# A change to a kernel

A Trainium2 kernel in raw Bass. Each change is traced through the code before it is run; then its result is given, and at the end why.

## The inputs

From the reference program:

~~~python
D_MODEL = 1024
BATCH = 1
SEQ = 512
DEPTH = 2
N_MIXERS = 2
N_POOL_LAYERS = (DEPTH + N_MIXERS - 1) // N_MIXERS
N_MLA_LAYERS = DEPTH // N_MIXERS
EXPAND = 2
POOL_WIDTH = EXPAND * D_MODEL
POOL_WINDOWS = (2, 4, 8, 16)
N_POOL_GROUPS = len(POOL_WINDOWS)
POOL_GROUP = POOL_WIDTH // N_POOL_GROUPS
N_HEADS = 16
QK_NOPE_DIM = 128
QK_ROPE_DIM = 64
QK_HEAD_DIM = QK_NOPE_DIM + QK_ROPE_DIM
V_HEAD_DIM = 128
Q_LORA_RANK = 384
KV_LORA_RANK = 256
MLA_WIDTH = N_HEADS * V_HEAD_DIM
MLA_IN_WIDTH = Q_LORA_RANK + KV_LORA_RANK + QK_ROPE_DIM + MLA_WIDTH
ROPE_THETA = 10000.0
Q_BLOCK = 128
EPS = 1e-6
DEPTH_2 = 1
ATT_PATTERNS = ((128, 1), (512, 4), (2048, 16))
ATT_GROUPS = len(ATT_PATTERNS)
ATT_HEADS = 8
ATT_HEAD_DIM = 64
ATT_WIDTH = ATT_HEADS * ATT_HEAD_DIM
ATT_BLOCK = 128
RWKV_WIDTH = D_MODEL
RWKV_HEAD_DIM = 64
RWKV_HEADS = RWKV_WIDTH // RWKV_HEAD_DIM
DECAY_LORA = 64
AAA_LORA = 64
GATE_LORA = 160
D_FF = 2816
CONV_WIDTH = 3
N_BRANCHES = 2
RMS_EPS = 1e-6
def setup_inputs(seed=0):
    out = dict(first_inputs(seed))
    for name, value in second_inputs(seed + 1).items():
        if name != "x":
            out[name + "_2"] = value
    return out
def setup_inputs(seed=0):
    import zlib
    import numpy as np
    out = dict(_drawn_inputs(seed))
    spreads = {}
    factors = {'pool_norm': 3.812,
     'pool_scale': 6.007,
     'mla_norm': 8.0,
     'mla_q_norm': 8.0,
     'mla_kv_norm': 8.0,
     'b_ada_2': 2.833,
     'norm1_w_2': 6.232,
     'b_gate_2': 8.0,
     'w2_2': 173.986,
     'a0_2': 8.0,
     'k_k_2': 200.0,
     'k_a_2': 8.0,
     'lnx_w_2': 200.0,
     'lnx_b_2': 200.0,
     'norm2_w_2': 29.568,
     'conv_b_2': 64.0,
     'w0_2': 7.651,
     'w_att_out_2': 2.76}
    for name, (base, spread) in spreads.items():
        noise = np.random.default_rng([zlib.crc32(name.encode()), seed]).standard_normal(out[name].shape)
        drawn = base * np.exp(spread * noise) if base else spread * noise
        out[name] = __import__('jax').numpy.asarray(drawn.astype(out[name].dtype))
    for name, factor in factors.items():
        out[name] = (out[name] * factor).astype(out[name].dtype)
    return out
~~~

## The kernel

This version passes the check below. Parts that the changes do not touch are left out, as marked.

~~~python
from contextlib import ExitStack, nullcontext
import numpy as np
import concourse.bass as bass
from concourse import mybir
P = 128
S = 512
D = 1024
DT = D // P
EPS = 1e-6
POOL_WINDOWS = (2, 4, 8, 16)
PAD = 16
HEADS = 16
# ... lines 13 to 23 left out
PAIRS = D // P
# ... lines 25 to 28 left out
FT = D_FF // P
# ... lines 30 to 56 left out
STRIP0 = {}
for _name, _n, _m in STREAM:
    STRIP0[_name] = sum(n * m for _, n, m in STREAM[:len(STRIP0)])
# ... lines 60 to 85 left out
HEAD_STRIPS = [("q", 0), ("kv", 0)]
# ... lines 87 to 111 left out
        before = sum(2 if k % m != 1 else 1 for k in range(n + 1) if (k - n) % 2 == 0)
        return (STRIP0[ph] // 2 + before) * 16
    before = STRIP0[ph] // 2 + j // 2 + 1
# ... lines 115 to 130 left out
def att_rows(blocks):
    rows = []
# ... lines 133 to 150 left out
GRAM_TAKEN = {name: n + 1 for n, name in enumerate(("D", "DA", "U", "E16", "E32", "ak", "qb", "qk"))}
GRAM_MADE = {name: n + 1 for n, name in enumerate(("D", "A", "ak", "qb", "qk"))}
def levels_taken(k):
    return sum(len(level) for level in LEVELS[:k])
def level_made(w, k):
    return sum(len(level) > w for level in LEVELS[:k]) + 1
TAKEN_ALL = levels_taken(len(LEVELS))
MADE_ALL = [sum(len(level) > w for level in LEVELS) for w in range(2)]
HEAD_ROWS = (slice(0, CH), slice(CH, P))
# ... lines 160 to 167 stand in the diff
def build(nc, a, out):
    with ExitStack() as ctx:
        def sb(name, shape, dt=F32, stack=None):
            return (stack or ctx).enter_context(nc.sbuf_tensor(name, shape, dt))
        sems = {}
        def sem(name):
            if name not in sems:
                sems[name] = ctx.enter_context(nc.semaphore(name))
            return sems[name]
        bank = [ctx.enter_context(nc.psum_tensor(f"bank{b}", [P, S], F32)) for b in range(8)]
        scratch = nc.dram_tensor("stat_scratch", [4, S * ATT_HEADS], F32, kind="Internal").ap()
        x_kept = nc.dram_tensor("x_kept", [P, DT * S], F32, kind="Internal").ap()
        gates_kept = nc.dram_tensor("gates_kept", [PAIRS, 2, P, S], F32, kind="Internal").ap()
# ... lines 181 to 186 left out
        xT = sb("xT", [P, DT * S])
# ... lines 188 to 213 left out
        def tile(buf, i):
            return buf[:, i * S:(i + 1) * S]
# ... lines 216 to 259 left out
        with ExitStack() as st:
# ... lines 261 to 275 left out
            with ExitStack() as st2:
                yr = sb("yr", [P, PAIRS * S], F32, st2)
                with ExitStack() as st3:
                    wlow = sb("wlow", [P, S], F32, st3)
                    glow = sb("glow", [P, 2 * S], F32, st3)
# ... lines 281 to 284 left out
                    pcol = [sb(f"pcol{b}", [P, 16], F32, st3) for b in range(3)]
# ... lines 286 to 288 left out
                    vT = [sb(f"vT{b}", [P, S], F32, st3) for b in range(2)]
# ... lines 290 to 303 left out
                    Rr = sb("Rr", [P, S], F32, st3)
                    Kr = sb("Kr", [P, S], F32, st3)
# ... lines 306 to 329 left out
        V, A, G, M = nc.vector, nc.scalar, nc.gpsimd, nc.tensor
        products_done, raw_split = sem("products_done"), sem("raw_split")
        raw_loaded = [sem(f"raw_loaded{b}") for b in range(2)]
        evac = [sem(f"bank_taken{b}") for b in range(4)]
# ... lines 334 to 336 left out
        fill = lambda ph, b: FILL0[ph][b]
# ... lines 338 to 345 left out
        def gate_dst(p, j):
            return bank[GATE_BANK[min(p, 2)][j]]
# ... lines 348 to 373 left out
        def strip_source(ph, i, j):
# ... lines 375 to 384 left out
            if ph in ("mz", "heads"):
                kind, pair = ("z", j) if ph == "mz" else HEAD_STRIPS[j]
# ... lines 387 to 414 left out
        for name, rows in VEC_ROWS:
            full = a[name]
            if name == "mu_shift_2":
                vec_dmas.append((VEC0[name] + 26, 1, 32, full[0:1, 26 * P:RWKV_IN]))
                full, rows = full[:, 0:26 * P], 26
# ... lines 420 to 465 left out
                    sp.dma_start(x_kept, xT[:, :]).then_inc(sem("x_kept"), 16)
# ... lines 467 to 487 left out
        def _(pool):
# ... lines 489 to 542 left out
            def split_strips(ph, n, m, i):
                    for j in range(m):
                        s = STRIP0[ph] + i * m + j
                        par = s % 2 if ph == "rkv" else j % 2
                        _, K, W = strip_source(ph, i, j)
# ... lines 548 to 642 left out
        def add_squares(dve, name, d, which=None):
# ... lines 644 to 646 left out
            add = V.tensor_tensor(acc, acc, x, ALU.add) if d else V.tensor_copy(acc, x)
# ... lines 648 to 679 left out
        h_out = [(hH[d], hL[d]) for d in range(DT)]
# ... lines 681 to 684 left out
        def _(pe):
            def strip_ready(s, half):
                pe.wait_ge(raw_split, split_value(s, half))
            def product(dst, slot, W, c0, cw, acts, first=True, last=True, half_at=None, strip=None, ready=None):
                n = len(acts)
                for k in range(n):
                    if strip is not None and k in (0, first_half(n)):
                        strip_ready(strip, int(k > 0))
                    if ready is not None:
                        pe.wait_ge(ready[0], ready[1] + k)
                    wh = whi[slot][:, k * W + c0:k * W + c0 + cw]
                    wl = wlo[slot][:, k * W + c0:k * W + c0 + cw]
                    M.matmul(dst, wh, acts[k][0], start=(first and k == 0), stop=False)
                    M.matmul(dst, wh, acts[k][1], start=False, stop=False)
                    mm = M.matmul(dst, wl, acts[k][0], start=False, stop=(last and k == n - 1))
                    if half_at is not None and k + 1 == half_at:
                        mm.then_inc(products_done, 1)
                return mm
            def bank_free(ph, b, n):
                if isinstance(n, int) and fill(ph, b) + n == 0:
                    return
                pe.wait_ge(evac[b], fill(ph, b) + n)
# ... lines 707 to 749 left out
            def out_product(ph, acts, ready):
                with pe.Fori(0, 2) as i:
                    for nn in range(2):
                        for half in range(2):
                            pe.wait_ge(ready, half * 8 + 8)
                            s = STRIP0[ph] + i * 4 + nn * 2 + half
                            for j in range(2):
# ... lines 757 to 759 left out
                                product(bank[b][:, :], half, 256, j * P, P, acts[half * 8:half * 8 + 8],
                                        first=(half == 0), last=(half == 1), strip=s if j == 0 else None)\
# ... lines 762 to 808 left out
            def take_bank(name, i):
                b, n = HEAD_USE[name, i]
                if n > 0:
                    pe.wait_ge(evac[b], n)
# ... lines 813 to 817 left out
            def z_slice(i, n):
# ... lines 819 to 825 left out
                if k == DT - 1:
                    mm.then_inc(products_done, 1)
            def q_slice(i, n):
# ... lines 829 to 836 left out
                if n in (5, 8):
                    mm.then_inc(products_done, 1)
            def k_slice(i, n):
# ... lines 840 to 849 left out
                if n == 3:
                    mm.then_inc(products_done, 1)
            def v_slice(i, n):
# ... lines 853 to 862 left out
                if n == 7:
                    mm.then_inc(products_done, 1)
            def out_slice(g, n):
# ... lines 866 to 874 left out
                if k == 7:
                    mm.then_inc(products_done, 1)
# ... lines 877 to 892 left out
            def attention(i):
# ... lines 894 to 927 left out
                pe.wait_ge(evac[HEAD_USE["k0", i][0]], HEAD_USE["k0", i][1] + 1)
                pe.wait_ge(evac[HEAD_USE["k1", i][0]], HEAD_USE["k1", i][1] + 1)
# ... lines 930 to 980 left out
            with pe.Fori(0, 2) as i:
                for nn in range(2):
                    two_tiles("mla_out", STRIP0["mla_out"] + i * 2 + nn, nn, i,
# ... lines 984 to 986 left out
            units_before = 0
            for g in range(3):
                sg = STRIP0["att"] + g * 6
                if g == 0:
                    four_tiles("att", sg, 0, h_out, (sem("norm.lo"), NORM0["n_1"]["lo"] + 1))
                for kind in range(2):
                    for j in range(2):
                        if kind or (g and j):
                            two_tiles("att", sg + kind * 2 + j, j, 3 * g + kind, h_out)
                units = att_units(g)
                def scores(u):
                    U = units_before + u
                    if U >= 4:
                        pe.wait_ge(sem("att.exp"), U - 2)
                    blocks = units[u][1]
                    base = (units[u][0] // 2) * S
                    for n, (qb, kb0, nk, c0) in enumerate(att_rows(blocks)):
                        for h in range(2):
                            rows = slice(h * 64, h * 64 + 64)
                            M.matmul(bank[score_slot(U + h)][:, c0:c0 + nk * P],
                                     aq[rows, base + qb * P:base + (qb + 1) * P],
                                     ak[rows, base + kb0 * P:base + (kb0 + nk) * P],
                                     start=(n == 0), stop=False, skip_group_check=True)
                    for h in range(2):
# ... lines 1011 to 1024 left out
                        mm.then_inc(sem("att.s"), 1)
                for j in range(2):
                    if j == 1:
                        scores(0)
                    for blk in range(4):
# ... lines 1030 to 1040 left out
                        if blk % 2 == 1:
                            mm.then_inc(products_done, 1)
                def values_taken(banks):
                    for b in banks:
                        pe.wait_ge(evac[b], fill("att", b) + 3 * g + 3)
                def turned(u):
                    U = units_before + u
                    pe.wait_ge(sem("att.exp"), U + 1)
                    if U >= 1:
                        pe.wait_ge(sem("att.te"), U)
# ... lines 1051 to 1053 left out
                    mm.then_inc(sem("att.t"), 1)
                def values(t):
                    u, blocks = 2 * t, units[2 * t][1]
                    pair = units[u][0] // 2
                    first = u == 0 or units[u - 1][0] // 2 != pair
                    pe.wait_ge(sem("att.te"), units_before + u + 2)
                    if first and 4 * g + pair > 0:
                        pe.wait_ge(sem("att.num"), 4 * g + pair)
                    for n, (qb, kb) in enumerate(blocks):
                        for c in range(2):
                            v0 = kb * S + (2 * pair + c) * 64
                            mm = M.matmul(bank[7][c * 64:c * 64 + 64, qb * P:(qb + 1) * P], av[:, v0:v0 + 64],
                                          apT[(units_before + u + c) % 4][:, n * P:(n + 1) * P],
                                          start=(first and n == 0), stop=True, skip_group_check=True)
                    mm.then_inc(sem("att.pv"), 2)
                def following(j):
                    if g + 1 < ATT_GROUPS:
                        bank_free("att", j, 3 * g + 3)
                        product(bank[j][:, :], 0, 256, j * P, P, h_out, strip=sg + 6 if j == 0 else None)\
                            .then_inc(products_done, 1)
                    elif j == 0:
                        bank_free("lora", 0, 0)
# ... lines 1076 to 1089 stand in the diff
                    if 2 * t + 4 < len(units):
                        scores(2 * t + 4)
                following(1)
                values(len(units) // 2 - 1)
                units_before += len(units)
            bank_free("lora", 2, 0)
            product(bank[2][:, :], 1, 160, 0, P, h_out, strip=STRIP0["lora"] + 1).then_inc(products_done, 1)
            bank_free("lora", 3, 0)
            product(bank[3][0:32, :], 1, 160, P, 32, h_out).then_inc(products_done, 1)
            def gate_part(p, n):
                part, i = divmod(n, 3)
                turn, k = divmod(part, DT)
                j = GATE_ORDER[min(p, 1)][turn]
                s, odd, dst = STRIP0["rkv"] + p * 3 + 2, p % 2, gate_dst(p, j)
                if i == 0 and turn == 0 and k in (0, first_half(DT)):
                    strip_ready(s, int(k > 0))
                wh, wl = [w[odd][:, k * 256 + j * P:k * 256 + (j + 1) * P] for w in (whi, wlo)]
                mm = M.matmul(dst[:, :], wl if i == 2 else wh, h_out[k][int(i == 1)],
                              start=(k == 0 and i == 0), stop=(k == DT - 1 and i == 2))
                if k == DT - 1 and i == 2:
                    mm.then_inc(products_done, 1)
            def rkv_slice(p, odd, n):
# ... lines 1112 to 1123 left out
                if k == DT - 1 or (z == 2 and k == 0):
                    mm.then_inc(products_done, 1)
# ... lines 1126 to 1134 left out
            def lora_products(q):
                pe.wait_ge(sem("lw.ld"), (q + 1) * 32)
                if q == 0:
                    pe.wait_ge(sem("lora.act"), 1)
                    pe.wait_ge(evac[3], fill("lora", 3) + 1)
                    pe.wait_ge(sem("att.num"), 12)
                else:
                    pe.wait_ge(sem("rk.sig"), q)
                if q == 1:
                    pe.wait_ge(sem("cmb.used"), 4)
                    pe.wait_ge(sem("gt.taken"), 1)
                M.matmul(lora_bank(q)[:, :], lw2[0:64, :], wlow[0:64, :], start=True, stop=True)
                M.matmul(bank[7][:, :], lw2[64:128, :], wlow[64:128, :], start=True, stop=True)\
                    .then_inc(sem("rk.lora"), 1)
# ... lines 1149 to 1156 left out
            def bonus_sums(q):
                pe.wait_ge(sem("rk.bon"), q + 1)
                if q >= 2:
                    pe.wait_ge(sem("gt.taken"), 2 * q + 2)
                M.matmul(bank[6][:, :], same[64][:, :], Rr[:, :], start=True, stop=True)\
                    .then_inc(sem("rk.bs"), 1)
# ... lines 1163 to 1173 left out
            def wide_part(q):
                def rkv(lo, hi):
                    for n in range(lo, hi):
                        rkv_slice(q, q % 2, n)
                lora_products(q)
                rkv(0, 2)
                if q >= 2:
                    variances(q - 2)
                rkv(2, 8)
                if q >= 2:
                    pe.wait_ge(sem("inv.dve"), q * TAKEN_ALL)
                    bonus_sums(q - 1)
                else:
                    pe.wait_ge(sem("gt.taken"), 2)
                rkv(8, 16)
                if q >= 2:
                    key_norms(q)
# ... lines 1191 to 1199 stand in the diff
                for n in range(3 * DT):
                    gate_part(q, n)
                pe.wait_ge(sem("rk.bonus"), q)
                pe.wait_ge(sem("rk.y"), q)
                for n in range(3 * DT, 6 * DT):
                    gate_part(q, n)
            def mix_part(kind, i, half, k, n):
                K, dst = (4 if kind == "a" else PAIRS), bank[MIX_BANK[kind][i % 2][half]]
                if n == 0 and k == 0:
                    if i >= 2:
                        pe.wait_ge(sem("mx.att_taken" if kind == "a" else "mx.r_taken"), 2 * (i - 2) + half + 1)
                    elif (kind, i, half) == ("r", 0, 1):
# ... lines 1212 to 1230 left out
                if k == K - 1 and n == 1:
                    mm.then_inc(products_done, 1)
                if k == K - 1 and n == 2:
                    mm.then_inc(sem("mx.att" if kind == "a" else "mx.rr"), 1)
# ... lines 1235 to 1261 left out
            def gram(q, name):
                b, left, right = {"D": (1, bT, aT[q % 2]), "A": (0, aT[q % 2], bT), "ak": (7, kkT, aT[q % 2]),
                                  "qb": (0, bT, rT[q % 2]), "qk": (7, kkT, rT[q % 2])}[name]
                if name == "D":
                    pe.wait_ge(sem("rk.kr"), q + 1)
                    pe.wait_ge(evac[1], fill("rkv", 1) + min(q + 1 + (q == 0), PAIRS))
                elif name == "A":
                    pe.wait_ge(sem("gt.taken"), 2 * q + 2)
                    pe.wait_ge(evac[0], fill("rkv", 0) + min(q + 1 + (q == 0), PAIRS))
# ... lines 1271 to 1277 left out
            def turn(b, x, signal, by=identity):
# ... lines 1279 to 1292 left out
                               identity if right == "I" else inv_t[right]).then_inc(sem(f"inv.pe{w}"), 1)
# ... lines 1294 to 1341 left out
            def chain(p):
# ... lines 1343 to 1356 left out
                pe.wait_ge(evac[2], fill("rkv", 2) + min(p + 2, PAIRS))
# ... lines 1358 to 1362 left out
                else:
                    pe.wait_ge(sem("gt.taken"), 4)
# ... lines 1365 to 1461 left out
            for u in range(4):
                i, nn = divmod(u, 2)
                for kk_ in range(3):
# ... lines 1465 to 1467 left out
                    for j in range(2):
# ... lines 1469 to 1471 left out
                        product(bank[b][:, :], j6 % 2, 256, j * P, P, acts, first=(kk_ == 0),
                                last=(kk_ == 2), strip=STRIP0["down"] + i * 6 + j6 if j == 0 else None,
                                ready=(sem("up.lo"), UP_CREDIT + k0 + 1) if u == 0 and j == 0 else None)\
                            .then_inc(products_done, 1)
# ... lines 1476 to 1486 left out
        def _(act):
# ... lines 1488 to 1493 left out
            def product_ready(s, half):
                act.wait_ge(products_done, done_value(s, half))
# ... lines 1496 to 1506 left out
            for g in range(4):
                s0 = STRIP0["pool"] + 6 * g
                for t in range(4):
# ... lines 1510 to 1513 left out
                    A.copy(upad[n % 2][:, PAD:PAD + S], bank[t][:, :]).then_inc(evac[t], 1)
                for t in range(4):
                    if g >= 1:
                        act.wait_ge(evac[t], 3 * g)
                    product_ready(s0 + 2 + t // 2, t % 2)
                    A.activation(tile(zp, t), bank[t][:, :], ACT.Silu).then_inc(evac[t], 1)
            act_norm(act, "n_mla", xt, D, lambda e, d: e.wait_ge(*out_tile_taken("pool_out", d)), h_out)
# ... lines 1521 to 1524 left out
            for t, (s, half, b) in enumerate(((0, 0, 0), (0, 1, 1), (1, 0, 2), (1, 1, 3), (2, 1, 0))):
                product_ready(s0 + s, half)
                A.copy(lat_t[t], bank[b][:, :]).then_inc(evac[b], 1)
            act.wait_ge(sem("trig.r"), 1)
            A.activation(sinT[:, :], tile(ang, 0), ACT.Sin).then_inc(sem("trig.s"), 1)
            A.activation(tile(ang, 1), tile(ang, 0), ACT.Sin, scale=0.5).then_inc(sem("trig.s"), 1)
# ... lines 1531 to 1533 left out
            def take_z(i, j):
                for half in range(2):
                    product_ready(STRIP0["mz"] + i * 2 + j, half)
                    A.activation(dtile(zm, i * 4 + j * 2 + half), bank[j * 2 + half][:, :], ACT.Silu)\
                        .then_inc(evac[j * 2 + half], 1)
# ... lines 1539 to 1545 left out
            def take_queries(i):
                head_products("q", i, 0)
                for h in range(2):
                    b = HEAD_USE[f"q{h}", i][0]
                    A.copy(tile(qT, h), bank[b][:, :]).then_inc(evac[b], 1)
            def take_keys(i):
                head_products("kv", i, 0)
                for h in range(2):
                    b = HEAD_USE[f"k{h}", i][0]
                    A.activation(tile(kT, h), bank[b][:, :], ACT.Copy, scale=QK_SCALE).then_inc(evac[b], 1)
            def take_values(i):
# ... lines 1557 to 1559 left out
                for n, name in enumerate(("va", "vb")):
                    b = HEAD_USE[name, i][0]
                    A.copy(vN[:, n * 512:(n + 1) * 512], bank[b][:, :]).then_inc(evac[b], 1)
            def take_condition(i):
                b = HEAD_USE["ada", i][0]
                act.wait_ge(sem("ada.col"), i + 1)
                A.copy(ada[:, i * 6:(i + 1) * 6], bank[b][:, 0:6]).then_inc(evac[b], 1)
            def upper_part(t):
                act.wait_ge(sem("m.y"), t // 2 * 4 + 4)
                A.copy(y2H[:, t * S:(t + 1) * S], tile(zm, t)).then_inc(sem("m.hi"), 1)
            def attention(i):
# ... lines 1571 to 1577 left out
                def take_turned(u):
# ... lines 1579 to 1582 left out
                    A.copy(probT[u % 2][:, 0:w], turn_bank[:, 0:w]).then_inc(sem("m.te"), 1)
# ... lines 1584 to 1649 left out
            act_upper(act, "n_1", h_out, [ada[:, d:d + 1] for d in range(DT)])
            act.wait_ge(sem("norm.lo"), NORM0["n_1"]["lo"] + DT)
            units_before = 0
            for g in range(3):
                sg = STRIP0["att"] + g * 6
                for kind, dst in ((0, aq), (1, ak)):
                    for t in range(4):
                        product_ready(sg + kind * 2 + t // 2, t % 2)
                        o, x = tile(dst, t), bank[t][:, :]
                        if g:
                            o, x = o.rearrange("p (b q) -> p b q", b=4), x.rearrange("p (q b) -> p b q", b=4)
                        A.activation(o, x, ACT.Copy, scale=ATT_DIM ** -0.5 if kind == 0 else 1.0)\
                            .then_inc(evac[t], 1)
                units = att_units(g)
                def exponentials(u):
                    h, blocks = units[u]
                    U = units_before + u
                    act.wait_ge(sem("att.max"), U + 1)
                    if U >= 2:
                        act.wait_ge(sem("att.t"), U - 1)
                    for qb, kb0, nk, c0 in att_rows(blocks):
# ... lines 1671 to 1673 left out
                    ex.then_inc(sem("att.exp"), 1)
                exponentials(0)
                exponentials(1)
                for b in range(4):
                    product_ready(sg + 5, b // 2)
                    A.copy(tile(av, b), bank[b][:, :]).then_inc(evac[b], 1)
                def take_pair(u):
                    h = units[u][0]
                    act.wait_ge(sem("att.pv"), units_before + u + 1)
                    A.copy(tile(num[g], h // 2), bank[7][:, :]).then_inc(sem("att.num"), 1)
# ... lines 1684 to 1691 left out
            act.wait_ge(sem("att.exp"), units_before)
            act.wait_ge(sem("att.max"), units_before)
# ... lines 1694 to 1712 left out
            act.wait_ge(sem("att.pv"), units_before)
            for dst, src in lora_loads(0):
                act.dma_start(dst, src).then_inc(sem("lw.ld"), 16)
            def load_lora(p):
                for dst, src in lora_loads(p):
                    act.dma_start(dst, src).then_inc(sem("lw.ld"), 16)
            def sigmoids(q):
                act.wait_ge(sem("rk.lora"), q + 1)
                if q > 0:
                    act.wait_ge(sem("rk.kr"), q)
                pc = pcol[q % 3]
                act.wait_ge(sem("rk.pc"), q + 1)
                A.activation(lwd[:, :], lora_bank(q)[:, :], ACT.Sigmoid, bias=pc[:, 3:4])
                A.activation(aa[:, :], bank[7][:, :], ACT.Sigmoid, bias=pc[:, 4:5]).then_inc(sem("rk.sig"), 1)
            for pr in range(4):
                if pr >= 1:
                    act.wait_ge(sem("cmb.pe"), pr)
                for g in range(3):
                    f = (fac0 if g == 0 else fac[:, 32 * g:32 * g + 32])[:, :]
                    f = f.rearrange("p (k h) -> p k h", k=4)[:, :, 2 * pr:2 * pr + 2]
                    A.copy(spread[g][:, :].rearrange("p (k h e) -> p k h e", k=4, h=2),
                           f.unsqueeze(3).to_broadcast([P, 4, 2, 64])).then_inc(sem("cmb.f"), 1)
                if pr == 0:
                    act.wait_ge(evac[0], fill("lora", 0) + 1)
                    A.activation(wlow[0:64, :], wlow[0:64, :], ACT.Tanh).then_inc(sem("lora.act"), 1)
                if pr == 1:
                    for b in (2, 3):
                        act.wait_ge(evac[b], fill("lora", b) + 1)
                    A.activation(tile(glow, 0), tile(glow, 0), ACT.Sigmoid)
                    A.activation(glow[0:32, S:2 * S], glow[0:32, S:2 * S], ACT.Sigmoid).then_inc(sem("lora.act"), 1)
                if pr == 2:
                    sigmoids(0)
                    load_lora(1)
            def load_gate(p):
                act.wait_ge(sem("rk.g"), p + 1)
# ... lines 1748 to 1750 left out
            def load_mix_gates(i):
                if i == 0:
                    act.wait_ge(sem("gt.kept"), 16 * 2)
                    act.wait_ge(sem("rk.kr"), PAIRS)
                    act.wait_ge(sem("inv.dve"), PAIRS * TAKEN_ALL)
                else:
                    act.wait_ge(sem("gt.kept"), 16 * (2 * i + 2))
# ... lines 1758 to 1768 left out
            def key_squares(q):
                act.wait_ge(sem("rk.kk"), q + 1)
                A.activation(tile(sq, 0), kk[:, :], ACT.Square).then_inc(sem("rk.sq"), 1)
            def key_lengths(q):
                act.wait_ge(sem("rk.ss"), q + 1)
                A.activation(tile(sq, 1), bank[3][:, :], ACT.Sqrt).then_inc(sem("rk.nr"), 1)
            def decays(q):
                act.wait_ge(sem("rk.lp"), q + 1)
                A.activation(epos[:, :], cc[:, :], ACT.Exp)
                A.activation(fade[q % 2][:, 0:CHUNKS - 1], fade[q % 2][:, 0:CHUNKS - 1], ACT.Exp)
                A.activation(lwd[:, :], lwd[:, :], ACT.Exp)
                act.drain()
                A.activation(cc[:, :], cc[:, :], ACT.Exp, scale=-1.0).then_inc(sem("rk.ex"), 1)
# ... lines 1782 to 1785 left out
            def wide_part(q):
                more = q < PAIRS
                if q >= 2:
                    load_gate(q - 2)
                if q == PAIRS:
                    load_mix_gates(0)
                if more:
                    sigmoids(q)
                    if q + 1 < PAIRS:
                        load_lora(q + 1)
                if more:
                    decays(q)
                    key_squares(q)
                if q >= 2:
# ... lines 1800 to 1814 stand in the diff
                    A.copy(rhs[:, :], bank[2][:, c * CH:(c + 1) * CH]).then_inc(sem("sq.re"), 1)
                for c in range(CHUNKS):
                    cs = slice(c * CH, (c + 1) * CH)
                    take_right_side(c)
                    act.wait_ge(sem("sq.sa"), p * CHUNKS + c + 1)
                    A.copy(sa[:, :], bank[5][:, cs]).then_inc(sem("sq.se"), 1)
                    if c + 1 < CHUNKS:
                        act.wait_ge(sem("sq.s"), p * (CHUNKS - 1) + c + 1)
                        A.activation(state[:, :], bank[4][:, cs], ACT.Copy, scale=fade[p % 2][:, c:c + 1])\
                            .then_inc(sem("sq.st"), 1)
                act.wait_ge(sem("sq.y"), p + 1)
                act.wait_ge(sem("rk.y"), p + 1)
                A.activation(gn_y[:, :], bank[3][:, :], ACT.Copy, scale=SCAN_SCALE ** -2).then_inc(sem("gn.y"), 1)
# ... lines 1828 to 1836 stand in the diff
                if p + 2 <= PAIRS:
                    wide_part(p + 2)
                    if p + 2 < PAIRS:
                        take_gates(p + 2)
                    else:
# ... lines 1842 to 1847 left out
            act_norm(act, "n_2", xt, D, lambda e, d: e.wait_ge(*out_tile_taken("wo", d)), h_out,
                     [ada[:, 3 * DT + d:3 * DT + d + 1] for d in range(DT)])
            act.wait_ge(sem("norm.lo"), NORM0["n_2"]["lo"] + DT)
            with act.Fori(0, 11) as i:
                s0 = STRIP0["up"] + i * 2
                for t in range(4):
# ... lines 1854 to 1856 left out
                    A.activation(tile(sq if t < 2 else hf, t % 2), bank[t][:, :], ACT.Identity,
                                 scale=dcol("conv_w_2", n + 4 * FT), bias=dcol("conv_b_2", n))\
                        .then_inc(sem("up.tap"), 1)
                    if t >= 2:
                        act.wait_ge(evac[t - 2], fill("up", t - 2) + i + 1)
# ... lines 1862 to 1866 left out
            for d in range(DT - 1):
# ... lines 1868 to 1871 left out
                if d == DT - 3:
                    act.wait_ge(raw_split, split_value(STRIP0["down"] + 11, 1))
# ... lines 1874 to 1881 left out
            for t in (1, 3):
                y = ytok[:, t * D:(t + 1) * D]
                A.activation(y, y, ACT.Copy, scale=rinv4[:, t:t + 1]).then_inc(sem("fin.act"), 1)
        @block.vector
        def _(dve):
            def product_ready(s, half):
                dve.wait_ge(products_done, done_value(s, half))
# ... lines 1889 to 1893 left out
            for u in range(8):
                t, half = divmod(u, 2)
                dve.wait_ge(sem("xt.t"), u + 1)
                V.tensor_copy(x4[:, half * 4:half * 4 + 4, t * P:(t + 1) * P],
                              bank[4 + u % 3][:, :].rearrange("p (d t) -> p d t", d=4)).then_inc(sem("xt.taken"), 1)
            dve.wait_ge(sem("gain.t"), 1)
            V.tensor_copy(vec[:, 0:DT], bank[3][:, 0:DT]).then_inc(sem("gain.taken"), 1)
# ... lines 1901 to 1936 left out
            for g, w in enumerate(POOL_WINDOWS):
                s0 = STRIP0["pool"] + 6 * g
                for t in range(4):
                    u = upad[t % 2]
                    dve.wait_ge(evac[t], 3 * g + 1)
# ... lines 1942 to 1958 left out
                for t in range(4):
                    product_ready(s0 + 4 + t // 2, t % 2)
                    dve.wait_ge(evac[t], 3 * g + 2)
                    y = tmp[t % 2][:, 0:S]
                    V.scalar_tensor_tensor(y, bank[t][:, :], col("pool_scale", 4 * g + t), tile(zp, t),
                                           ALU.mult, ALU.mult).then_inc(evac[t], 1)
# ... lines 1965 to 1967 left out
            def residual(ph, strips, last, name, gate=None, squares=(None,)):
                for t in range(DT):
                    product_ready(STRIP0[ph] + t // 4 * 2 * strips + t // 2 % 2 * strips + last, t % 2)
                    b = t // 2 % 2 * 2 + t % 2
                    add = V.tensor_tensor(xt[t], bank[b][:, :], xt[t], ALU.add) if gate is None else \
                        V.scalar_tensor_tensor(xt[t], bank[b][:, :], ada[:, gate + t:gate + t + 1], xt[t],
                                               ALU.mult, ALU.add)
                    add.then_inc(evac[b], 1)
# ... lines 1976 to 2002 left out
            def rotate(x, t, turned, rows):
                V.tensor_tensor(t, x[0:rows, :], cosT[0:rows, :], ALU.mult)
                for q in range(0, rows, 32):
                    o = q ^ 32
                    last = V.tensor_tensor(turned[q:q + 32, :], x[o:o + 32, :], sinT[q:q + 32, :], ALU.mult)
                return last
            product_ready(STRIP0["lat"] + 3, 1)
            rotate(bank[2], a2_[0:64, :], a1_, 64).then_inc(evac[2], 1)
# ... lines 2011 to 2032 left out
            def attention(i):
# ... lines 2034 to 2065 left out
                def take_z():
                    for j in range(2):
# ... lines 2068 to 2070 left out
                        cp.then_inc(evac[b], 1)
# ... lines 2072 to 2134 left out
            def take_out(g):
                for j in range(2):
                    product_ready(HEAD_S["o", g], j)
                    b = HEAD_USE[f"o{j}", g][0]
                    V.tensor_tensor(xt[2 * g + j], bank[b][:, :], xt[2 * g + j], ALU.add).then_inc(evac[b], 1)
# ... lines 2140 to 2146 left out
            dve.wait_ge(evac[HEAD_USE["ada", HEAD_PAIRS - 1][0]], HEAD_USE["ada", HEAD_PAIRS - 1][1] + 1)
# ... lines 2148 to 2169 left out
            for g in range(3):
                units = att_units(g)
                def maxima(u):
                    h, blocks = units[u]
                    U = units_before + u
                    dve.wait_ge(sem("att.s"), U + 1)
                    rows = att_rows(blocks)
# ... lines 2177 to 2184 left out
                    last.then_inc(sem("att.max"), 1)
                def take_turned(u):
                    U = units_before + u
                    w = len(units[u][1]) * P
                    dve.wait_ge(sem("att.t"), U + 1)
                    if U >= 4:
                        dve.wait_ge(sem("att.pv"), U // 2 * 2 - 2)
                    V.tensor_copy(apT[U % 4][:, 0:w], bank[6][:, 0:w]).then_inc(sem("att.te"), 1)
# ... lines 2193 to 2206 left out
            for g in range(3):
                last = V.tensor_tensor(facs[g], zden[:, :], negs[g], ALU.subtract)
# ... lines 2209 to 2213 left out
            V.tensor_tensor(zden[:, :], dens[0], dens[1], ALU.add)
            dve.drain()
            V.tensor_tensor(zden[:, :], zden[:, :], dens[2], ALU.add)
# ... lines 2217 to 2219 left out
            for g in range(3):
                last = V.tensor_tensor(facs[g], facs[g], zden[:, :], ALU.mult)
            last.then_inc(sem("st.f"), 1)
            def shifted(z, mu_c, rest, out_, rows=P):
                V.tensor_scalar(out_, z[0:rows, :], rest, None, ALU.mult)
                dve.drain()
                return V.scalar_tensor_tensor(out_[:, 1:S], z[0:rows, 0:S - 1], mu_c, out_[:, 1:S], ALU.mult, ALU.add)
            mu = VEC0["mu_shift_2"]
            for n, (b, half, out_, rows) in enumerate(((0, (0, 1), wlow[:, :], P), (2, (1, 0), tile(glow, 0), P),
                                                       (3, (1, 1), glow[0:32, S:2 * S], 32))):
                product_ready(STRIP0["lora"] + half[0], half[1])
                shifted(bank[b], vec[0:rows, mu + 24 + n:mu + 25 + n], one_minus_mu[0:rows, 24 + n:25 + n], out_, rows).then_inc(evac[b], 1)
                dve.drain()
            def by_chunk(x):
                return x.rearrange("p (c t) -> p c t", c=CHUNKS)
            def masked(dst, x, name):
                m = chunk_mask[name][:, :].unsqueeze(1).to_broadcast([P, CHUNKS, CH])
                return V.tensor_tensor(by_chunk(dst[:, :]), by_chunk(x[:, :]), m, ALU.mult)
            def columns_of(q):
                pc = pcol[q % 3]
                V.tensor_copy(pc[:, 0:3], vec[:, mu:mu + 24].rearrange("p (j r) -> p j r", j=3)[:, :, q:q + 1])
                w0 = VEC0["w0_2"]
                V.tensor_copy(pc[:, 3:10], vec[:, w0:w0 + 56].rearrange("p (j r) -> p j r", j=7)[:, :, q:q + 1])
                V.tensor_copy(pc[:, 10:11], one_minus_ka[:, q:q + 1])
                V.tensor_copy(pc[:, 11:14], one_minus_mu[:, 0:24].rearrange("p (j r) -> p j r", j=3)[:, :, q:q + 1])
                dve.drain()
                V.memset(pc[:, 14:15], 0.0).then_inc(sem("rk.pc"), 1)
# ... lines 2247 to 2253 stand in the diff
                V.tensor_scalar(kk[:, :], Kr[:, :], pcol[q % 3][:, 5:6], None, ALU.mult).then_inc(sem("rk.kk"), 1)
            def log_decays(q):
                dve.wait_ge(sem("rk.sig"), q + 1)
                V.tensor_scalar(lwd[:, :], lwd[:, :], -float(np.exp(-0.5)), None, ALU.mult)
                dve.drain()
                V.tensor_tensor_scan(cc[:, :], restart[:, :], lwd[:, :], 0.0, ALU.mult, ALU.add)
                dve.drain()
                V.tensor_copy(mid[:, :], cc[:, CH // 2 - 1:S:CH])
                dve.drain()
                V.tensor_tensor(by_chunk(cc[:, :]), by_chunk(cc[:, :]),
                                mid[:, :].unsqueeze(2).to_broadcast([P, CHUNKS, CH]), ALU.subtract)
                dve.drain()
                V.tensor_tensor(fade[q % 2][:, 0:CHUNKS - 1], cc[:, CH - 1:S - CH:CH], mid[:, 1:CHUNKS], ALU.add)
                V.tensor_tensor(lwd[:, :], cc[:, :], lwd[:, :], ALU.subtract).then_inc(sem("rk.lp"), 1)
# ... lines 2268 to 2275 left out
            def decayed_keys(q):
                pc, par = pcol[q % 3], q % 2
# ... lines 2278 to 2290 left out
                V.scalar_tensor_tensor(Rr[:, :], Kr[:, :], pc[:, 7:8], Rr[:, :], ALU.mult, ALU.mult)\
                    .then_inc(sem("rk.bon"), 1)
            def take_bonus(q):
                dve.wait_ge(sem("rk.bs"), q + 1)
                V.tensor_tensor(bonus[q % 2][:, :], bank[6][:, :], vT[q % 2][:, :], ALU.mult).then_inc(sem("rk.bonus"), 1)
            def finished(p):
                x, pc = gn_x, pcol[p % 3]
# ... lines 2298 to 2300 left out
                V.scalar_tensor_tensor(x[:, :], gn_y[:, :], pc[:, 8:9], gn_dev[:, :], ALU.mult, ALU.mult)
                dve.drain()
                V.scalar_tensor_tensor(x[:, :], x[:, :], pc[:, 9:10], bonus[p % 2][:, :], ALU.add, ALU.add)
# ... lines 2304 to 2306 left out
                dve.drain()
            def late_row(k):
                split(tile(rH, k), tile(rL, k), tile(yr, k)).then_inc(sem("mx.late"), 1)
                dve.drain()
            def wide_part(q):
# ... lines 2312 to 2318 stand in the diff
                take_bonus(q - 1)
                if more:
                    take_product(q, 0, Rr)
                if q >= 2:
                    finished(q - 2)
                if more:
                    take_product(q, 2, vT[q % 2])
            def prepared(q):
                def gram(name):
                    dve.wait_ge(sem("rk.gram"), q * 5 + GRAM_MADE[name])
                def taken(dst, b, mask):
# ... lines 2330 to 2373 left out
            def combine(pr):
                dve.wait_ge(sem("cmb.pe"), pr + 1)
                n_ = [tile(num[g], pr) for g in range(3)]
                for g in range(3):
                    last = V.tensor_tensor(n_[g], n_[g], bank[4 + g][:, :], ALU.mult)
                last.then_inc(sem("cmb.used"), 1)
                dve.drain()
                V.tensor_tensor(n_[1], n_[1], n_[2], ALU.add)
                dve.drain()
                V.tensor_tensor(tile(at, pr).rearrange("p (q b) -> p b q", b=4), n_[1].rearrange("p (b q) -> p b q", b=4),
                                n_[0].rearrange("p (q b) -> p b q", b=4), ALU.add).then_inc(sem("att.at"), 1)
            V.memset(restart[:, :], 1.0)
# ... lines 2386 to 2391 stand in the diff
            combine(1)
            dve.drain()
            take_product(0, 0, Rr)
            combine(2)
            log_decays(0)
            combine(3)
            dve.drain()
            take_product(0, 2, vT[0])
# ... lines 2400 to 2402 left out
            wide_part(1)
            dve.wait_ge(sem("x_kept"), 16)
# ... lines 2405 to 2417 left out
            for i in range(4):
                for half in range(2):
                    dve.wait_ge(sem("mx.sig"), i * 4 + half + 1)
                    dve.wait_ge(sem("mx.att"), i * 2 + half + 1)
# ... lines 2422 to 2440 left out
            with dve.Fori(0, 11) as i:
                for t in range(4):
# ... lines 2443 to 2448 left out
                    V.scalar_tensor_tensor(acc[:, 2:S], u[:, 0:S - 2], dcol("conv_w_2", n), acc[:, 2:S],
                                           ALU.mult, ALU.add).then_inc(evac[t], 1)
# ... lines 2451 to 2462 left out
            for t in range(DT):
                product_ready(STRIP0["down"] + t // 4 * 6 + t // 2 % 2 * 3 + 2, t % 2)
                b = t // 2 % 2 * 2 + t % 2
                V.scalar_tensor_tensor(xt[t], bank[b][:, :], ada[:, 5 * DT + t:5 * DT + t + 1], xt[t],
                                       ALU.mult, ALU.add).then_inc(evac[b], 1)
# ... lines 2468 to 2500 left out
~~~

## The check

Each version is built for the chip and then run in the instruction-level simulator with its race detector on. The run must end, and the outputs must be finite and agree with the reference within bounds. A version can fail by a data race, a semaphore race, a deadlock, NaN or inf, wrong values, a read of memory that it has not written, or a refusal by the build. The simulator fills memory that was never written with NaN and refuses most reads of bytes that still belong to an earlier tile.

## Change 1, to the kernel above

~~~diff
--- before.py
+++ after.py
@@ -160,8 +160,7 @@
 HELD = (5, 6)
 GATE_BANK = ((0, 7), (4, 5), (0, 6))
 GATE_ORDER = ((1, 0), (0, 1))
-GATES_BESIDE = {6: (0, 24), 12: (24, 27), 14: (27, 30), 16: (30, 33), 17: (33, 36), 19: (36, 39), 20: (39, 42),
-                21: (42, 45), 23: (45, 48)}
+GATES_BESIDE = {3: (0, 20), 6: (20, 34), 15: (34, 48)}
 MIX_BANK = {"a": ((0, 1), (5, 3)), "r": ((7, 6), (4, 2))}
 EARLY_ROWS = 6
 LEVEL_BANK = ((1, 6),) * 7 + ((7,), (6,))
@@ -1076,14 +1075,14 @@
                         product(bank[0][:, :], 0, P, 0, P, h_out, half_at=1, strip=STRIP0["lora"])\
                             .then_inc(products_done, 1)
                 for t in range(len(units) // 2):
+                    if 2 * t + 2 == len(units):
+                        following(0)
                     turned(2 * t)
                     if t == 0:
                         values_taken((0, 1))
                         scores(2)
                     else:
                         values(t - 1)
-                    if 2 * t + 2 == len(units):
-                        following(0)
                     turned(2 * t + 1)
                     if t == 0:
                         values_taken((2, 3))
@@ -1191,9 +1190,10 @@
                 rkv(16, 20)
                 if q >= 2:
                     gate(q - 2, q)
+                else:
+                    bonus_sums(0)
                 rkv(20, 24)
                 if q == 1:
-                    bonus_sums(0)
                     key_norms(1)
             def gates(q):
                 pe.wait_ge(evac[0], fill("rkv", 0) + q + 1)
@@ -1800,15 +1800,22 @@
                     deviations(q - 2)
                 if more:
                     key_lengths(q)
+            def take_gate(q, turn):
+                j = GATE_ORDER[min(q, 1)][turn]
+                if turn == 0:
+                    if q < 2:
+                        act.wait_ge(sem("x_kept"), 16)
+                    else:
+                        act.wait_ge(sem("gt.kept"), (q - 1) * 16)
+                product_ready(STRIP0["rkv"] + q * 3 + 2, turn)
+                A.copy(tile(xT, q % 2 * 2 + j), gate_dst(q, j)[:, :]).then_inc(sem("gt.taken"), 1)
             def take_gates(q):
-                for turn, j in enumerate(GATE_ORDER[min(q, 1)]):
-                    if turn == 0:
-                        if q < 2:
-                            act.wait_ge(sem("x_kept"), 16)
-                        else:
-                            act.wait_ge(sem("gt.kept"), (q - 1) * 16)
-                    product_ready(STRIP0["rkv"] + q * 3 + 2, turn)
-                    A.copy(tile(xT, q % 2 * 2 + j), gate_dst(q, j)[:, :]).then_inc(sem("gt.taken"), 1)
+                take_gate(q, 0)
+                take_gate(q, 1)
+            def first_term(z, out_):
+                product_ready(STRIP0["rkv"] + 3 + z // 2, (1, 0, 1)[z])
+                A.activation(out_[:, :], bank[z][:, :], ACT.Copy, scale=pcol[1][:, 11 + z:12 + z])\
+                    .then_inc(sem(f"rk.first{z}"), 1)
             def chain(p):
                 def take_right_side(c):
                     act.wait_ge(sem("sq.r"), p * CHUNKS + c + 1)
@@ -1828,9 +1835,19 @@
                 A.activation(gn_sq[:, :], bank[3][:, :], ACT.Square, scale=SCAN_SCALE ** -2).then_inc(sem("gn.q"), 1)
             key_squares(0)
             key_lengths(0)
+            take_gate(0, 0)
             decays(0)
-            take_gates(0)
-            wide_part(1)
+            take_gate(0, 1)
+            act.wait_ge(sem("rk.bon"), 1)
+            first_term(1, Kr)
+            sigmoids(1)
+            load_lora(2)
+            act.wait_ge(sem("rk.bs"), 1)
+            first_term(0, Rr)
+            first_term(2, vT[1])
+            key_squares(1)
+            decays(1)
+            key_lengths(1)
             take_gates(1)
             for p in range(PAIRS):
                 chain(p)
@@ -2247,7 +2264,12 @@
             def take_product(q, z, out_):
                 pc = pcol[q % 3]
                 product_ready(STRIP0["rkv"] + q * 3 + z // 2, (1, 0, 1)[z])
-                shifted(bank[z], pc[:, z:z + 1], pc[:, 11 + z:12 + z], out_[:, :]).then_inc(evac[z], 1)
+                if q == 1:
+                    dve.wait_ge(sem(f"rk.first{z}"), 1)
+                    V.scalar_tensor_tensor(out_[:, 1:S], bank[z][:, 0:S - 1], pc[:, z:z + 1], out_[:, 1:S],
+                                           ALU.mult, ALU.add).then_inc(evac[z], 1)
+                else:
+                    shifted(bank[z], pc[:, z:z + 1], pc[:, 11 + z:12 + z], out_[:, :]).then_inc(evac[z], 1)
                 dve.drain()
             def take_key(q):
                 take_product(q, 1, Kr)
@@ -2312,7 +2334,10 @@
                 more = q < PAIRS
                 if q >= 2:
                     dve.wait_ge(sem("gn.y"), q - 1)
-                if more:
+                if q == 1:
+                    take_key(1)
+                    log_decays(1)
+                elif more:
                     columns_of(q)
                     log_decays(q)
                     take_key(q)
@@ -2386,6 +2411,7 @@
             dve.drain()
             V.memset(restart[:, 0:S:CH], 0.0)
             columns_of(0)
+            columns_of(1)
             take_key(0)
             dve.wait_ge(sem("att.num"), 12)
             combine(0)
~~~

### Trace

1. The hunks, in order.
   - `GATES_BESIDE`: three entries instead of nine, still covering gate parts 0 to 47.
   - PE attention: `following(0)` moves from after `turned(2 * t)` and `values(t - 1)` to before `turned(2 * t)` in the last trip. Banks 0, 6, 7; `products_done`, `evac[0]`, `att.exp`.
   - PE `wide_part`: `bonus_sums(0)` moves between rkv slices 19 and 20. Bank 6, `Rr`, `rk.bs`.
   - ACT: `take_gates` is split into `take_gate(q, turn)`, and `first_term` is added. Banks 0, 1, 2; `Kr`, `Rr`, `vT[1]`; new semaphores `rk.first0`, `rk.first1`, `rk.first2`.
   - ACT: `wide_part(1)` is written out in a new order after `take_gate(0, 0)` and `take_gate(0, 1)`.
   - DVE: `take_product` for q = 1 adds only the shifted term; `take_key(1)` goes before `log_decays(1)`; `columns_of(1)` moves early.

2. `GATES_BESIDE` ranges are (0,20), (20,34), (34,48): contiguous, 48 parts, each issued once and in order. Part 24 starts turn 1, now inside the second range. The code that consumes the keys is left out, so the banks in use at keys 3 and 6 cannot be checked. No finding rests on it.

3. The attention move. Does anything order `following(0)` after the last reader of bank 0? For g < 2 it runs `bank_free("att", 0, 3 * g + 3)` and then `product(bank[0][:, :], ...)` with `first=True`. The wait is for `evac[0]` at fill + 3g + 3. The three ACT takes of bank 0 in group g are queries, keys and values, so the third is `A.copy(tile(av, 0), bank[0])`. That happens at the start of the group, before the later score units. The wait therefore says nothing about scores placed in bank 0 afterwards.

4. Do scores occupy bank 0? The definition of `score_slot` is left out, so its banks are bounded by printed use. Bank 6 carries turned probabilities (`V.tensor_copy(apT..., bank[6])`) and bank 7 carries values. Value products of the group occupy banks 0 to 3, and `scores(0)` is issued among them, at j == 1, without an evac wait; units 0 and 1 must sit in banks 4 and 5. `scores(U)` waits `att.exp >= U - 2` from U = 4 on, which proves units up to U-3 finished: a ring of four slots. `scores(2)` is preceded only by `values_taken((0, 1))`; the wait for banks 2 and 3 comes after it. The remaining two slots can only be banks 0 and 1.

5. Which unit is in bank 0 in the last trip? Every group's `scores(0)` must start on banks 4 and 5, as those are the ones free of value products, so `units_before` is a multiple of 4 at each group. With 8 heads and, for illustration, 8 units, t runs 0 to 3; the last trip has t = 3. Units 6 and 7 were issued by `scores(6)` in trip 1 or 2, and have U % 4 of 2 and 3: banks 0 and 1. The same residue holds for any count that is a multiple of 4. If the two slots were exchanged, the old `following(0)`, after only unit 2t was known finished, would have hit the unfinished unit 2t+1; so unit 2t is in bank 0.

6. The waits PE has passed at the new position. Trip t-1 ends with `turned(2t - 1)`, which waits `att.exp >= units_before + 2t`. That proves units 0 to 2t-1 exponentiated. Unit 2t needs `att.exp >= units_before + 2t + 1`, which is the first wait inside `turned(2 * t)`:
   `pe.wait_ge(sem("att.exp"), U + 1)`.
   In the old order that wait stood before `following(0)`. Now it stands after it. With 8 units and g = 0, PE has seen 6 and needs 7.

7. Could another wait in `following(0)` supply the order? `strip=sg + 6` waits `raw_split`, raised for the split of a weight strip on another engine. The strip belongs to the next group, and no printed line makes that split depend on the exponentials of unit 2t. `values(t - 1)` formerly also stood before it and waits `att.te` for units up to 2t-1, again not 2t. In the last group `bank_free("lora", 0, 0)` has the same kind of evac target and writes bank 0 too. Nothing closes this access.

8. What the reader does. ACT `exponentials(U)` waits `att.max >= U + 1` and `att.t >= U - 1`, then reads the score bank; DVE `maxima` reads it before that. For unit 6 ACT needs `att.t >= 5`, met after `turned(4)`, so its read can run in the same span as PE's new product. The Trainium skill's PSUM page states that a TensorE write and a ScalarE or VectorE access to one bank and quadrant at once is a collision error, and software must guard by bank. Here both share bank 0 on all four quadrants, with the same bytes.

9. `first_term` and `take_product(1, z)`. Are the ACT write and the DVE add ordered? ACT increments `rk.first{z}` on the activation; DVE waits for 1, then reads `bank[z]` and `out_`, and only then increments `evac[z]`. Column 0 comes from ACT alone, which matches `shifted`. `Kr` is guarded by `rk.bon >= 1`, `Rr` by `rk.bs >= 1`. `pcol[1]` is written by `columns_of(1)` with drains, before `rk.bon`. Closed.

10. Does the reordered start form a cycle? ACT `first_term(1)` needs rkv slices 0 to 7, whose bank 7 predecessor needs `gt.taken >= 1`, now given earlier. PE `bonus_sums(0)` needs `rk.bon`, raised by DVE before `wide_part(1)`. DVE `take_bonus(0)` needs `rk.bs`; ACT `first_term(0)` needs `rk.bs`; slices 20 to 23 follow on PE. `sigmoids(1)` precedes `log_decays(1)`'s wait. `key_squares(1)` follows `rk.kk` of `take_key(1)`, and `key_lengths(1)` follows PE's `key_norms(1)`. No cycle in printed lines.

11. Weighing. The attention access comes earliest in the kernel and is unordered on every schedule, so a happens-before detector meets it in group 0. The later hunks show no fault in printed lines, apart from the unseen consumer of `GATES_BESIDE`. The forecast is an unordered PE write to bank 0 against the reads of the last even unit's scores.

Verdict before the run: it fails with a data race (chance of passing: 8 in 100).

### Result

The version failed with a data race.

~~~text
PsumBankConflict: PSUM bank conflict (core 0): PE WRITE(bank0) and the earlier DVE READ(bank0) both use PSUM bank 0, partitions 0-31, and nothing orders them: the earlier instruction is DVE instruction #761 and engine PE is only synchronized with DVE instructions through #760.
Prior Instruction I-17640 : DVE TensorReduce wait:S[att.s]>=15 out=[dt.float32@nmax_set+22:[[96, 128], [8, 2]]] in=[dt.float32@bank0_set:[[512, 128], [256, 2], [1, 256]]] op=AluOpType.max axis=AxisListType.X negate=True  update:S[att.max]++1
Current Instruction I-6288 :  PE Matmult wait:S[raw_split]>=153 out=[dt.float32@bank0_set:[[512, 128], [1, 512]]] in=[dt.float32r@hbuf_set:[[8192, 128], [1, 512]], dt.float32r@whi0_set:[[2048, 128], [1, 128]]] start_tensor_calc=True stop_tensor_calc=False tile_size=(128, 128) tile_position=(0, 0) 
~~~

## Trying a fix

Step 6 found this fault. The DVE read waits att.s>=15, so it is maxima of unit 14, in bank0; PE's write waiting raw_split>=153 is following(0). The repair can supply att.exp for unit 2t before that write, which keeps the early place.

~~~diff
--- before.py
+++ after.py
@@ -1077,4 +1077,5 @@
                 for t in range(len(units) // 2):
                     if 2 * t + 2 == len(units):
+                        pe.wait_ge(sem("att.exp"), units_before + 2 * t + 1)
                         following(0)
                     turned(2 * t)
~~~

The added wait orders both readers of unit 2t before the product, since exponentials waits att.max first. It adds no cycle: that exponential needs att.t only up to units_before + 2t - 1, and turned(2t - 1) has already raised one more. The last group's lora product is covered too. The main risk is a hidden second fault, likeliest in the earlier gate parts of GATES_BESIDE, whose consumer is left out. Chance of passing: 77 in 100.

The patched version passed the check.

The run confirms the added wait in the simulator; the patched version was not run on a chip. It cures the fault: bank 0 is written only after unit 2t's exponential, in all three groups. It gives up the product's overlap with that exponential, but keeps it ahead of the `att.te` wait and `values(t - 1)`. The forecast's gate parts risk was a guess at left-out lines, and no second fault appeared. No hunk was tested alone.

## Why change 1 failed

The rule that decides is in the Trainium skill's PSUM page: accesses by two engines to one bank and quadrant must be ordered. That page says a collision raises an error and can corrupt reads. The product could also overwrite scores before they are used. A chip is exposed whenever the product starts before both reads of unit 2t have ended (not run).

Before the change, the `att.exp` wait in `turned(2 * t)` stood ahead of the product and protected both readers, because that exponential itself waits for `att.max`.

The trace in hindsight. The forecast before the first run was right. Step 6 decided it. Steps 4 and 5 inferred the score banks, since `score_slot` is left out; the message confirms bank 0 for unit 14, and 14 % 4 is 2, as step 5 held. The 8 units there were an illustration: `att.s>=15` and `nmax_set+22` (query block 2, head 6) point to 16 units in group 0, so PE has seen 14 and needs 15. Step 2 left the use of `GATES_BESIDE` open, and steps 9 and 10 closed the ACT and DVE reordering. Those hunks stay unchanged in the patched version, so its pass settles these doubts for the simulator, for the hunks together.

To carry over. When a matmul into a shared PSUM bank is moved ahead of a wait in a software pipeline, list every access by another engine to the same bank and quadrants that may still be pending. Check that the waits left before the matmul cover those accesses, since an evac count may cover only an earlier use of the bank.
